# A change to a kernel

A Trainium2 kernel in raw Bass. Each change is traced through the code before it is run; then its result is given, and at the end why.

## The inputs

From the reference program:

~~~python
D_MODEL = 1024
BATCH = 1
SEQ = 2048
DEPTH = 1
DEC_BATCH = 8
DEC_SEQ = 8
PAST_LEN = 16384
PAGE_SIZE = 128
HEAD_DIM = D_MODEL // 16
M_HEADS = 6
G_HEADS = 6
H_HEADS = 4
M_W = M_HEADS * HEAD_DIM
G_W = G_HEADS * HEAD_DIM
H_W = H_HEADS * HEAD_DIM
D_MIX = M_W + G_W + H_W
CONV_W = 4
D_FF = 4 * D_MODEL
CHUNK = 64
EPS = 1e-6
SPLITS = (M_W, M_W, M_W, M_W, M_HEADS, M_HEADS,
          3 * G_W, G_W, G_HEADS, G_HEADS,
          H_W, H_W, H_W, H_W)
P_IN = 4 * M_W + 2 * M_HEADS + 4 * G_W + 2 * G_HEADS + 4 * H_W
kernel_name = 'hybrid_mlstm_gdn_hgrn2_step'
F32 = jnp.float32
_drawn_inputs = setup_inputs
def setup_inputs(seed: int = 0) -> dict:
    key = jax.random.key(seed)
    ks = jax.random.split(key, 32)
    def nrm(k, shape, s):
        return jax.random.normal(k, shape, F32) * s
    def gain(k, shape):
        return 1.0 + 0.02 * jax.random.normal(k, shape, F32)
    dt = jnp.exp(jax.random.uniform(ks[19], (DEPTH, G_HEADS), F32, math.log(1e-3), math.log(1e-1)))
    return {
        'x_prompt': nrm(ks[0], (BATCH, SEQ, D_MODEL), 1.0),
        'x_sample': nrm(ks[1], (DEC_BATCH, DEC_SEQ, D_MODEL), 1.0),
        'state_mlstm_C': nrm(ks[2], (DEPTH, DEC_BATCH, M_HEADS, HEAD_DIM, HEAD_DIM), 0.1),
        'state_mlstm_n': nrm(ks[3], (DEPTH, DEC_BATCH, M_HEADS, HEAD_DIM), 0.1),
        'state_mlstm_m': nrm(ks[4], (DEPTH, DEC_BATCH, M_HEADS), 1.0),
        'state_gdn_S': nrm(ks[5], (DEPTH, DEC_BATCH, G_HEADS, HEAD_DIM, HEAD_DIM), 0.1),
        'state_gdn_conv': nrm(ks[6], (DEPTH, DEC_BATCH, CONV_W - 1, 3 * G_W), 1.0),
        'state_hgrn_S': nrm(ks[7], (DEPTH, DEC_BATCH, H_HEADS, HEAD_DIM, HEAD_DIM), 0.5),
        'c_prompt': nrm(ks[8], (BATCH, D_MODEL), 1.0),
        'c_sample': nrm(ks[9], (DEC_BATCH, D_MODEL), 1.0),
        'w_ada': nrm(ks[10], (DEPTH, D_MODEL, 6 * D_MODEL), 0.5 * D_MODEL ** -0.5),
        'b_ada': nrm(ks[11], (DEPTH, 6 * D_MODEL), 0.02),
        'norm_pre_mix': gain(ks[12], (DEPTH, D_MODEL)),
        'norm_post_mix': gain(ks[13], (DEPTH, D_MODEL)),
        'w_in': nrm(ks[14], (DEPTH, D_MODEL, P_IN), D_MODEL ** -0.5),
        'b_in': nrm(ks[15], (DEPTH, P_IN), 0.02),
        'mlstm_f_bias': jnp.linspace(3.0, 6.0, M_HEADS, dtype=F32)[None, :] + nrm(ks[16], (DEPTH, M_HEADS), 0.1),
        'gdn_conv_w': nrm(ks[17], (DEPTH, CONV_W, 3 * G_W), CONV_W ** -0.5),
        'gdn_A_log': jnp.log(jax.random.uniform(ks[18], (DEPTH, G_HEADS), F32, 1.0, 16.0)),
        'gdn_dt_bias': dt + jnp.log(-jnp.expm1(-dt)),
        'hgrn_lb_logits': nrm(ks[20], (DEPTH, H_W), 0.1),
        'mix_out_norm': gain(ks[21], (DEPTH, D_MIX)),
        'w_out': nrm(ks[22], (DEPTH, D_MIX, D_MODEL), D_MIX ** -0.5),
        'norm_pre_ffn': gain(ks[23], (DEPTH, D_MODEL)),
        'norm_post_ffn': gain(ks[24], (DEPTH, D_MODEL)),
        'w_ff1': nrm(ks[25], (DEPTH, D_MODEL, D_FF), D_MODEL ** -0.5),
        'w_ff2': nrm(ks[26], (DEPTH, D_FF, D_MODEL), D_FF ** -0.5),
    }
def setup_inputs(seed=0):
    import zlib
    import numpy as np
    out = dict(_drawn_inputs(seed))
    spreads = {}
    factors = {'norm_post_mix': 16.912,
     'mix_out_norm': 6.033,
     'norm_pre_ffn': 70.814,
     'norm_post_ffn': 88.898}
    for name, (base, spread) in spreads.items():
        noise = np.random.default_rng([zlib.crc32(name.encode()), seed]).standard_normal(out[name].shape)
        drawn = base * np.exp(spread * noise) if base else spread * noise
        out[name] = __import__('jax').numpy.asarray(drawn.astype(out[name].dtype))
    for name, factor in factors.items():
        out[name] = (out[name] * factor).astype(out[name].dtype)
    return out
~~~

## The kernel

This version passes the check below. Parts that the changes do not touch are left out, as marked.

~~~python
from contextlib import ExitStack
import numpy as np
import concourse.bass as bass
from concourse import mybir
F32 = mybir.dt.float32
F32R = mybir.dt.float32r
ALU = mybir.AluOpType
ACT = mybir.ActivationFunctionType
AX = mybir.AxisListType
P = 128
D = 1024
KT = D // P
# ... lines 13 to 15 left out
TILES = SEQ // P
# ... lines 17 to 81 left out
def prologue(nc, d, keep, hi, lo, c9):
    with ExitStack() as ctx:
        sb = lambda n, s, t=F32: ctx.enter_context(nc.sbuf_tensor("pro_" + n, s, t))
        S = Sems(nc, ctx, "pro_")
        T = TILES + 1
# ... lines 87 to 99 left out
        x_in, wa_in = ([S(f"{n}{u}") for u in range(4)] for n in ("x_in", "wa_in"))
# ... lines 101 to 108 left out
        def _(sp):
            def load_x(t):
# ... lines 111 to 113 left out
                sp.dma_start(x[0:n, u, :], d["x"][t * P:t * P + n, :]).then_inc(x_in[u], 16)
# ... lines 115 to 134 left out
            for t in range(3, T):
# ... lines 136 to 138 left out
        def _(pe):
# ... lines 140 to 174 left out
            for t in range(2, T):
                turn(t)
        @block.scalar
        def _(act):
# ... lines 179 to 182 left out
            def scale(t):
                n, u = rows(t), t % 4
                st = stat[0:n, u]
                act.wait_ge(x_in[u], 16 * (t // 4) + 16)
# ... lines 187 to 192 left out
                act.activation(x[0:n, u, :], x[0:n, u, :], ACT.Copy, scale=st[:, 2:3]).then_inc(scaled, 1)
            def split(t):
                n, u = rows(t), t % 2
                act.wait_ge(modded, t + 1 if t < TILES else t + 2)
                act.activation(hi[:, :, t * P:t * P + n], h[:, u, :, 0:n], ACT.Copy).then_inc(hi_ready, 1)
# ... lines 198 to 200 left out
            for t in range(T):
                split(t)
                if t + 4 < T:
                    scale(t + 4)
        @block.vector
        def _(dve):
# ... lines 207 to 247 left out
            for t in range(T):
# ... lines 249 to 251 left out
            split(T - 1)
# ... lines 253 to 257 left out
def project_in(nc, d, keep, hi, lo):
    with ExitStack() as ctx:
        sb = lambda n, s, t=F32: ctx.enter_context(nc.sbuf_tensor("pin_" + n, s, t))
        S = Sems(nc, ctx, "pin_")
# ... lines 262 to 368 left out
        def _(act):
            def split(p):
# ... lines 371 to 373 left out
                act.activation(whi[:, p % 2], w[:, p % 2], ACT.Copy).then_inc(whi_ready, 1)
# ... lines 375 to 552 left out
def gates(nc, d, keep, c9):
    with ExitStack() as ctx:
        sb = lambda n, s, t=F32: ctx.enter_context(nc.sbuf_tensor("gat_" + n, s, t))
        S = Sems(nc, ctx, "gat_")
# ... lines 557 to 627 left out
        def _(dve):
# ... lines 629 to 637 left out
            def running(v, out, src, op, initial, second):
                for b in range(v["seqs"]):
                    at = slice(b * v["len"], (b + 1) * v["len"])
                    ins = dve.tensor_tensor_scan(out[:, 0, at], second[0:v["rows"], 0:v["len"]] if second is not None
# ... lines 642 to 746 left out
def mixers(nc, d, keep, sample):
    with ExitStack() as ctx:
        pre = "smp_" if sample else "mix_"
        sb = lambda n, s, t=F32: ctx.enter_context(nc.sbuf_tensor(pre + n, s, t))
        S = Sems(nc, ctx, pre)
# ... lines 752 to 834 left out
        def _(sp):
# ... lines 836 to 859 left out
            if sample:
# ... lines 861 to 867 left out
                for oc in range(4):
                    sp.dma_start(keep["wr"][:, oc].rearrange("p k c -> p (k c)"), d["w_unit"][0, oc]).then_inc(keep["w_in"][oc], 16)
# ... lines 870 to 891 left out
        def _(pe):
# ... lines 893 to 904 left out
            def body(t, u, r, first, last):
# ... lines 906 to 924 left out
                def step(what, i):
# ... lines 926 to 950 left out
                    elif what == "mlstm":
# ... lines 952 to 957 left out
                        W = HD + 1
                        for h in range(MH):
                            par, j = h // 3, h % 3
                            pe.matmul(pa[:, par, j * W:(j + 1) * W], pm[:, h, :], v1[:, h, :], start=True, stop=True)
                        for j in range(3):
                            for b in range(NB if sample else 1):
                                for par in range(2):
                                    o = pa[:, par, (3 + j) * W:(4 + j) * W]
# ... lines 966 to 1086 left out
        def _(act):
# ... lines 1088 to 1109 left out
            def body(t, u, r, first, last):
                v = lambda n, c: t * n + c
                def step(what, i):
                    if what == "turn":
                        act.wait_ge(S("turned"), v(2, 2))
                        act.activation(hm(v1[:])[:, :, :, 0:HD], tok(pa, 3), ACT.Copy).then_inc(S("tok_a"), 1)
                        act.activation(hv[:].rearrange("p h c -> p (h c)"), pa[:, 1, 2 * P:4 * P], ACT.Copy
                                       ).then_inc(S("tok_a"), 1)
                    elif what == "hgrn":
                        act.wait_ge(S("ho"), v(1, 1))
                        act.activation(ym(y[:, Y_H:16, :]), pv(pd, HD, n=2), ACT.Copy).then_inc(S("y_h"), 1)
                        act.activation(kd[:].rearrange("p h c -> p (h c)"), pd[:, 0, P:3 * P], ACT.Copy).then_inc(S("kd"), 1)
                if not first:
                    finish(t - 1, 1 - u, r)
                if not sample:
                    act.wait_ge(S("lt"), v(1, 1))
                    act.activation(ltr[:], lt[:], ACT.Copy).then_inc(S("ltr"), 1)
                for l in range(halvings):
                    if l:
                        act.wait_ge(S("m1"), v(halvings, l + 1))
                        if l < BLOCKY:
                            act.activation(hm(m1[:, 0:MH]), pv(pb, P), ACT.Copy).then_inc(S("m1_copy"), 1)
                        else:
                            for rows, cols in corners(l):
                                ins = act.activation(hm(m1_of(l)[rows, 0:MH, cols]), pv(pb, P)[rows, :, :, cols], ACT.Copy)
# ... lines 1135 to 1144 left out
                act.activation(hm(vn[:]), pv(pb, HD), ACT.Copy).then_inc(S("vn"), 1)
# ... lines 1146 to 1228 left out
        def _(dve):
# ... lines 1230 to 1308 left out
            def body(t, u, r, first, last):
# ... lines 1310 to 1326 left out
                def step(what, i):
# ... lines 1328 to 1342 left out
                    elif what == "mlstm":
# ... lines 1344 to 1347 left out
                        W = HD + 1
                        then(dve.tensor_tensor(hm(num[:]), pv(pa, W, 3 * W), colh(u, Q_WI, W), ALU.mult))
                        ins = dve.tensor_tensor(hm(num[:]), hm(num[:]), pv(pa, W), ALU.add)
# ... lines 1351 to 1358 left out
                        if not sample:
                            then(dve.tensor_tensor(cm[:], cm[:], dc[u][:, 0, :].unsqueeze(2).broadcast_to([P, 3, W]), ALU.mult))
# ... lines 1361 to 1474 left out
def prompt_mixers(nc, d, keep):
    with ExitStack() as ctx:
        sb = lambda n, s, t=F32: ctx.enter_context(nc.sbuf_tensor("mix_" + n, s, t))
        S = Sems(nc, ctx, "mix_")
# ... lines 1479 to 1515 left out
        W = HD + 1
# ... lines 1517 to 1598 left out
        def _(pe):
            pe.wait_ge(S("const_in"), const_n)
            pe.wait_ge(S("consts"), CONSTS)
            def body(t, u, r, first=False, last=False, tail=False):
# ... lines 1603 to 1629 left out
                def mlstm():
# ... lines 1631 to 1634 left out
                    for h in range(MH):
                        par, j = h // 3, h % 3
                        pe.matmul(pd[:, par, j * W:(j + 1) * W], pm[:, h, :], v1[:, h, :], start=True, stop=True)
                    for h in HEADS_BY_PAIR:
                        par, j = h // 3, h % 3
                        mm = pe.matmul(pd[:, par, (3 + j) * W:(4 + j) * W], G[half(par), A_MQ + j, :], cm[half(par), j, :],
# ... lines 1641 to 1677 left out
                def mlstm_state():
                    for h in range(MH):
                        par, j = h // 3, h % 3
                        mm = pe.matmul(pc[half(par), 0, 3 * HD + j * W:3 * HD + (j + 1) * W], kw[:, h, :], v1[:, h, :],
# ... lines 1682 to 1806 left out
        def _(act):
# ... lines 1808 to 1823 left out
            def body(t, u, r, first=False, last=False, tail=False):
                v = lambda n, c: t * n + c
                b = lambda n, c: t * n + c - n
                def copy(l):
                    act.wait_ge(S("m1"), v(LEVELS, l + 1))
                    src = pv(product_in(l), P)
                    if l < BLOCKY:
                        act.activation(hm(m1[:, 0:MH]), src, ACT.Copy).then_inc(S("m1_copy"), 1)
                        return
                    for rows, cols in corners(l):
                        ins = act.activation(hm(m1_of(l)[rows, 0:MH, cols]), src[rows, :, :, cols], ACT.Copy)
                    ins.then_inc(S("m1_copy"), 1)
                def inverse(l):
                    act.wait_ge(*((S("u"), v(U, 2 * l - 1)) if l else (S("m1"), v(LEVELS, 1))))
                    act.activation(hm(x[:, 0:MH]), pv(update_in(l) if l else pb, P), ACT.Copy).then_inc(S("x"), 1)
                if not first:
                    for j, src in enumerate((pc, pd)):
                        act.wait_ge(S("round"), b(2, j + 1))
                        act.wait_ge(S("masked"), b(4, 2 * j + 2))
                        act.activation(ps[half(0), j:HH:2, half(1)], src[half(0), :, FAR], ACT.Copy).then_inc(S("far_read"), 1)
# ... lines 1844 to 1847 left out
                if not first:
                    act.wait_ge(S("masked"), b(4, 4))
                    for at in diagonal:
                        ins = act.activation(ps[at, :, at], near[at], ACT.Copy)
                    ins.then_inc(S("summed"), 1)
                    act.wait_ge(S("xr"), b(1, 1))
                    act.activation(vn[:], six_of(pc, 0), ACT.Copy).then_inc(S("vn"), 1)
                if not tail:
                    copy(1)
                    act.wait_ge(S("lt"), v(1, 1))
                    act.activation(ltr[:], lt[:], ACT.Copy, scale=-1.0).then_inc(S("ltr"), 1)
                if not first:
                    act.wait_ge(S("ho"), b(1, 1))
                    act.activation(ym(y[:, Y_H:16, :]), pv(pd, HD, n=2), ACT.Copy).then_inc(S("y_h"), 1)
                    act.activation(kd[:].rearrange("p h c -> p (h c)"), pd[:, 0, P:3 * P], ACT.Copy).then_inc(S("kd"), 1)
# ... lines 1863 to 1887 left out
                if not tail:
# ... lines 1889 to 1894 left out
                    act.activation(hm(v1[:])[:, :, :, 0:HD], tok(pd, 3), ACT.Copy).then_inc(S("tok_a"), 1)
                    act.activation(hv[:].rearrange("p h c -> p (h c)"), pd[:, 1, 2 * P:4 * P], ACT.Copy).then_inc(S("tok_a"), 1)
                    copy(6)
                    act.wait_ge(S("lx"), v(1, 1))
                    act.activation(hm(wn[:]), pv(pa, P), ACT.Copy, scale=-1.0).then_inc(S("w"), 1)
                    act.wait_ge(S("wx"), v(1, 1))
                    act.activation(hm(xf[:]), pv(pb, P), ACT.Copy).then_inc(S("xf"), 1)
# ... lines 1902 to 1955 left out
        def _(dve):
# ... lines 1957 to 1993 left out
            def body(t, u, r, first=False, last=False, tail=False):
# ... lines 1995 to 2042 left out
                if not first:
# ... lines 2044 to 2050 left out
                    then(dve.tensor_tensor(hm(num[:]), pv(pd, W, 3 * W), colh(t - 1, Q_WI, W), ALU.mult))
                    dve.tensor_tensor(hm(num[:]), hm(num[:]), pv(pd, W), ALU.add).then_inc(S("num"), 1)
# ... lines 2053 to 2085 left out
                if not first:
# ... lines 2087 to 2092 left out
                    for j in range(3):
                        ins = dve.scalar_tensor_tensor(cm[:, j, :], cm[:, j, :], dl[:, 0, j:j + 1],
                                                       pc[:, 0, 3 * HD + j * W:3 * HD + (j + 1) * W], ALU.mult, ALU.add)
# ... lines 2096 to 2117 left out
                                      ).then_inc(S("gated"), 1)
                if not tail:
                    dve.wait_ge(S("qk_g"), v(1, 1))
                    dve.tensor_tensor(hm(at_[:]), pv(pd, P), hm(ex[u][:, :, 1, :]), ALU.mult).then_inc(S("attn"), 1)
                    mask(pc, 0, v(2, 1))
                assert count[0] < STEPS
                dve.tensor_copy(den[:, 0, 2:3], den[:, 1, 2:3]).then_inc(S("step"), STEPS - count[0])
            tiles(body)
            dve.wait_ge(S("gs"), TILES + 1)
            dve.wait_ge(S("cm"), TILES + 1)
            dve.wait_ge(S("hs"), TILES + 1)
            dve.tensor_copy(den[:, 0, 3:4], den[:, 1, 3:4]).then_inc(S("states"), 3)
TB = 3
FB = [list(range(at, min(at + TB, TILES + 1))) for at in range(0, TILES + 1, TB)]
FN = [P * (len(b) if b[-1] < TILES else len(b)) for b in FB]
J = DFF // P
ROWN = [P] * TILES + [SAMP]
def rsqrt_refine(dve, refined, steps, ss, v, r):
    done = refined(steps)
    dve.tensor_scalar(v, ss, 1.0 / D, EPS, ALU.mult, ALU.add).then_inc(done, 1)
    dve.wait_ge(done, steps[0] + 1)
    dve.scalar_tensor_tensor(v, r, v, r, ALU.mult, ALU.mult).then_inc(done, 1)
    dve.wait_ge(done, steps[0] + 2)
    dve.tensor_scalar(v, v, -0.5, 1.5, ALU.mult, ALU.add).then_inc(done, 1)
    dve.wait_ge(done, steps[0] + 3)
    dve.tensor_tensor(r, r, v, ALU.mult).then_inc(done, 1)
    dve.wait_ge(done, steps[0] + 4)
    steps[0] += 4
def out_project(nc, d, keep):
    with ExitStack() as ctx:
        sb = lambda n, s, t=F32: ctx.enter_context(nc.sbuf_tensor("op_" + n, s, t))
        S = Sems(nc, ctx, "op_")
        T = TILES + 1
        wr, w_in = keep["wr"], keep["w_in"]
        w_hi, w_lo = (sb(n, [P, KT, KT, P], F32R) for n in ("w_hi", "w_lo"))
        yr = sb("yr", [P, 4, KT, P])
        y_hi, y_lo = (sb(n, [P, 2, KT, P], F32R) for n in ("y_hi", "y_lo"))
# ... lines 2155 to 2168 stand in the diff
                           "x_done", "x_sum", "x_log", "x_rstd", "x_refined", "xs_ready", "turned", "h_mod", "h_shift",
                           "h_hi", "h_lo", "refined", "pad"))
        block = ctx.enter_context(nc.Block())
        @block.sync
        def _(sp):
            def load_y(t):
                if t >= 4:
                    sp.wait_ge(y_lo_ready, t - 3)
                sp.dma_start(yr[:, t % 4, :, 0:ROWN[t]], d["yT"][t] if t < TILES else d["yT_s"]).then_inc(y_in[t % 4], 16)
            def load_x(t):
                n, u = ROWN[t], t % 3
                if t >= 3:
                    sp.wait_ge(x_out[u], (t // 3) * 16)
                    sp.wait_ge(xs_ready, t - 2)
                sp.dma_start(x[0:n, u, :], d["x"][t * P:t * P + n, :]).then_inc(x_in[u], 16)
            def weights(oc):
                sp.wait_ge(w_lo_ready, oc - 3)
                sp.dma_start(wr[:, oc % 4].rearrange("p k c -> p (k c)"), d["w_unit"][0, oc]).then_inc(w_in[oc % 4], 16)
            def save_x(t):
                n, u = ROWN[t], t % 3
                sp.wait_ge(x_done, t + 1)
                sp.dma_start(d["x1"][t * P:t * P + n, :], x[0:n, u, :]).then_inc(x_out[u], 16)
            def save_h(t):
                u = t % 2
                sp.wait_ge(h_lo_ready, t + 1)
                hi, lo = (keep["h0_hi"][:, t].bitcast(F32), keep["h0_lo"][:, t].bitcast(F32)) if t < TB else (d["h"][t, 0], d["h"][t, 1])
                sp.dma_start(hi, h_hi[:, u].bitcast(F32)).then_inc(h_out[u], 16)
                sp.dma_start(lo, h_lo[:, u].bitcast(F32)).then_inc(h_out[u], 16)
            def ff_weights():
                sp.wait_ge(w_lo_ready, KT)
                for c in range(4):
                    sp.dma_start(wr[:, c].rearrange("p k c -> p (k c)"), d["w_unit"][1, c]).then_inc(keep["w1_in"][c], 16)
            load_y(0)
            load_y(1)
            load_x(0)
            for oc in range(4, KT):
                weights(oc)
            load_y(2)
            load_x(1)
            for t in range(T):
                if t == 6:
                    ff_weights()
                if t + 3 < T:
                    load_y(t + 3)
                if t + 2 < T:
                    load_x(t + 2)
                if t >= 2:
                    save_h(t - 2)
                save_x(t)
            save_h(T - 2)
# ... lines 2219 to 2226 stand in the diff
                n, u = ROWN[t], t % 2
                pe.wait_ge(y_lo_ready, t + 1)
                if t >= 2:
                    pe.wait_ge(gated, t - 1)
                for half in range(2):
                    if t == 0:
                        pe.wait_ge(w_lo_ready, 4 * half + 4)
                    cols = slice(4 * half, 4 * half + 4)
                    dst = ps[0:n, u, half, :].rearrange("p (o c) -> p o c", c=P)
                    for k in range(KT):
                        pe.matmul(dst, y_hi[:, u, k, 0:n], w_hi[:, k, cols, :], start=(k == 0), stop=False)
                        pe.matmul(dst, y_hi[:, u, k, 0:n], w_lo[:, k, cols, :], start=False, stop=False)
                        mm = pe.matmul(dst, y_lo[:, u, k, 0:n], w_hi[:, k, cols, :], start=False, stop=(k == KT - 1))
                mm.then_inc(product, 1)
            def turn(t):
                n, u = ROWN[t], t % 2
                pe.wait_ge(xs_ready, t + 1)
                if t >= 2:
                    pe.wait_ge(h_mod, t - 1)
                for k in range(KT):
                    mm = pe.transpose(th[:, u, k, 0:n], xs[0:n, u, k * P:(k + 1) * P], keep["ident"][0:n, 0:n])
                mm.then_inc(turned, 1)
            for t in range(T):
                main(t)
                if t >= 1:
                    turn(t - 1)
            turn(T - 1)
        @block.scalar
        def _(act):
            act.preload_act_table_set(LN_EXP)
            act.dma_start(gate_p[:], d["gates"][NB:NB + 1, 0, :].broadcast_to([P, D])).then_inc(gate_in, 16)
            for b in range(NB):
                act.dma_start(gate_s[b * NT:(b + 1) * NT, :], d["gates"][b:b + 1, 0, :].broadcast_to([NT, D])).then_inc(gate_in, 16)
            def w_split(oc):
                act.wait_ge(w_in[oc % 4], 16 * (oc // 4) + 16)
                act.activation(w_hi[:, :, oc, :], wr[:, oc % 4], ACT.Copy).then_inc(w_hi_ready, 1)
            def y_split(t):
                n, u = ROWN[t], t % 2
                act.wait_ge(y_in[t % 4], 16 * (t // 4) + 16)
                if t >= 2:
                    act.wait_ge(product, t - 1)
                act.activation(y_hi[:, u, :, 0:n], yr[:, t % 4, :, 0:n], ACT.Copy).then_inc(y_hi_ready, 1)
# ... lines 2269 to 2272 left out
                act.activation(junk[0:n, :], ps[0:n, u].rearrange("p a c -> p (a c)"), ACT.Square, accum_out=st[:, 0:1]
                               ).then_inc(y_sum, 1)
                act.wait_ge(y_sum, t + 1)
                act.activation(st[:, 1:2], st[:, 0:1], ACT.Ln, scale=1.0 / D, bias=keep["eps"][0:n, :]).then_inc(y_log, 1)
                act.wait_ge(y_log, t + 1)
                act.activation(st[:, 2:3], st[:, 1:2], ACT.Exp, scale=-0.5).then_inc(y_rstd, 1)
            def x_stat(t):
                n, u = ROWN[t], t % 2
                st = stat[0:n, u]
                act.wait_ge(x_done, t + 1)
                act.activation(junk[0:n, :], x[0:n, t % 3, :], ACT.Square, accum_out=st[:, 3:4]).then_inc(x_sum, 1)
                act.wait_ge(x_sum, t + 1)
                act.activation(st[:, 4:5], st[:, 3:4], ACT.Ln, scale=1.0 / D, bias=keep["eps"][0:n, :]).then_inc(x_log, 1)
                act.wait_ge(x_log, t + 1)
                act.activation(st[:, 5:6], st[:, 4:5], ACT.Exp, scale=-0.5).then_inc(x_rstd, 1)
            def x_scale(t):
                n, u = ROWN[t], t % 2
                act.wait_ge(x_refined, t + 1)
                if t >= 2:
                    act.wait_ge(turned, t - 1)
                act.activation(xs[0:n, u, :], x[0:n, t % 3, :], ACT.Copy, scale=stat[0:n, u, 5:6]).then_inc(xs_ready, 1)
            def h_split(t):
                n, u = ROWN[t], t % 2
                act.wait_ge(h_shift, t + 1)
                if t >= 2:
                    act.wait_ge(h_out[u], 32 * (t // 2))
                act.activation(h_hi[:, u, :, 0:n], ht[:, u, :, 0:n], ACT.Copy).then_inc(h_hi_ready, 1)
            for oc in range(4):
                w_split(oc)
            y_split(0)
            for oc in range(4, KT):
                w_split(oc)
            y_split(1)
            for t in range(T):
                y_stat(t)
                if t + 2 < T:
                    y_split(t + 2)
                x_stat(t)
# ... lines 2311 to 2316 stand in the diff
            steps = [0]
            def refine(n, u, at):
                rsqrt_refine(dve, lambda _: refined, steps, *(stat[0:n, u, at + k:at + k + 1] for k in range(3)))
            def w_split(oc):
                dve.wait_ge(w_hi_ready, oc + 1)
                dve.tensor_tensor(w_lo[:, :, oc, :], wr[:, oc % 4], w_hi[:, :, oc, :].bitcast(F32), ALU.subtract
                                  ).then_inc(w_lo_ready, 1)
            def y_split(t):
                n, u = ROWN[t], t % 2
                dve.wait_ge(y_hi_ready, t + 1)
                dve.tensor_tensor(y_lo[:, u, :, 0:n], yr[:, t % 4, :, 0:n], y_hi[:, u, :, 0:n].bitcast(F32), ALU.subtract
                                  ).then_inc(y_lo_ready, 1)
            def h_split(t):
                n, u = ROWN[t], t % 2
                dve.wait_ge(h_hi_ready, t + 1)
                if n < P:
                    dve.wait_ge(pad, 2)
                dve.tensor_tensor(h_lo[:, u, :, 0:n], ht[:, u, :, 0:n], h_hi[:, u, :, 0:n].bitcast(F32), ALU.subtract
                                  ).then_inc(h_lo_ready, 1)
            def residual(t):
                n, u = ROWN[t], t % 2
                dve.wait_ge(y_rstd, t + 1)
                refine(n, u, 0)
                gate = gate_p if n == P else gate_s
                if t >= 1:
                    dve.wait_ge(x_done, t)
                dve.scalar_tensor_tensor(tmp[0:n, :], ps[0:n, u].rearrange("p a c -> p (a c)"), stat[0:n, u, 2:3],
                                         gate[0:n, :], ALU.mult, ALU.mult).then_inc(gated, 1)
                xt = x[0:n, t % 3, :]
                dve.wait_ge(x_in[t % 3], 16 * (t // 3) + 16)
                dve.wait_ge(gated, t + 1)
                dve.tensor_tensor(xt, xt, tmp[0:n, :], ALU.add).then_inc(x_done, 1)
            def modulate(t):
                n, u = ROWN[t], t % 2
                if n == P:
                    a, b = (keep[m][:, :, NB:NB + 1].broadcast_to([P, KT, P]) for m in ("A2", "B2"))
                    out, src = ht[:, u], th[:, u]
# ... lines 2354 to 2359 left out
                dve.tensor_tensor(out, src, a, ALU.mult).then_inc(h_mod, 1)
                dve.wait_ge(h_mod, t + 1)
                dve.tensor_tensor(out, out, b, ALU.add).then_inc(h_shift, 1)
            def rescale(t):
                n, u = ROWN[t], t % 2
                dve.wait_ge(x_rstd, t + 1)
                refine(n, u, 3)
                dve.tensor_copy(tmp[0:n, 0:1], stat[0:n, u, 0:1]).then_inc(x_refined, 1)
            for oc in range(4):
                w_split(oc)
            y_split(0)
            for oc in range(4, KT):
                w_split(oc)
            y_split(1)
            dve.wait_ge(gate_in, 16 * (NB + 1))
            for t in range(T):
                residual(t)
                if t == T - 1:
                    u = t % 2
                    dve.wait_ge(h_out[u], 32 * (t // 2))
                    dve.memset(h_hi[:, u, :, SAMP:P].bitcast(F32), 0.0).then_inc(pad, 1)
                    dve.memset(h_lo[:, u, :, SAMP:P].bitcast(F32), 0.0).then_inc(pad, 1)
                if t >= 1:
                    modulate(t - 1)
                rescale(t)
                if t + 2 < T:
                    y_split(t + 2)
                if t >= 1:
                    h_split(t - 1)
            modulate(T - 1)
            h_split(T - 1)
def feed_forward(nc, d, keep):
    with ExitStack() as ctx:
        sb = lambda n, s, t=F32: ctx.enter_context(nc.sbuf_tensor("ff_" + n, s, t))
        S = Sems(nc, ctx, "ff_")
        NBLK = len(FB)
        C = NBLK * J
# ... lines 2397 to 2403 stand in the diff
        tmp = sb("tmp", [P, TB, D])
        junk = sb("junk", [P, D])
        gate_p = sb("gate_p", [P, D])
        gate_s = sb("gate_s", [SAMP, D])
        stat = sb("stat", [P, TB, 3])
# ... lines 2409 to 2417 stand in the diff
        @block.sync
        def _(sp):
            def load_h(b):
                u = b % 2
                if b >= 2:
                    sp.wait_ge(first, (b - 1) * J)
                for i, t in enumerate(FB[b]):
                    sp.dma_start(h_hi[u][:, i].bitcast(F32), d["h"][t, 0]).then_inc(h_in[u], 16)
                    sp.dma_start(h_lo[u][:, i].bitcast(F32), d["h"][t, 1]).then_inc(h_in[u], 16)
            def load_x(b):
                if b:
                    sp.wait_ge(x_out, 16 * rows_before(b))
                for i, t in enumerate(FB[b]):
                    n = ROWN[t]
                    sp.dma_start(x[0:n, i, :], d["x1"][t * P:t * P + n, :]).then_inc(x_in, 16)
            def save_x(b):
                for i, t in enumerate(FB[b]):
                    n = ROWN[t]
                    sp.wait_ge(x_done, rows_before(b) + i + 1)
                    sp.dma_start(d["y"][t * P:t * P + n, :], x[0:n, i, :]).then_inc(x_out, 16)
            def load_w1(c):
                j = c % J
                if c >= 4:
                    sp.wait_ge(w1_lo_ready, c - 3)
                sp.dma_start(w1[:, c % 4].rearrange("p k c -> p (k c)"), d["w_unit"][1 + 2 * (j // 8), j % 8]
                             ).then_inc(w1_in[c % 4], 16)
            def load_w2(four):
                j = 4 * four % J
                if four >= 2:
                    sp.wait_ge(w2_lo_ready, 4 * four - 4)
                src = d["w_unit"][2 + 2 * (j // 8)][:, :, (j % 8) * P:(j % 8 + 4) * P].rearrange("o p c -> p o c")
                sp.dma_start(w2[:, four % 2].rearrange("p o k c -> p o (k c)"), src).then_inc(w2_in[four % 2], 16)
# ... lines 2450 to 2455 stand in the diff
                    load_w1(c + 4)
                if c % 4 == 3 and c + 5 < C:
                    load_w2(c // 4 + 2)
                if j == 8 and b + 1 < NBLK:
                    load_h(b + 1)
                if j == 8 and b:
                    save_x(b - 1)
                if j == 20 and b:
                    load_x(b)
            save_x(NBLK - 1)
            sp.wait_ge(x_out, 16 * (TILES + 1))
        @block.tensor
        def _(pe):
            def ff1(c):
                b, j = divmod(c, J)
                u, n, nt = c % 2, FN[b], len(FB[b])
                if j == 0 and b:
                    pe.wait_ge(h_in[b % 2], 32 * sum(len(FB[i]) for i in range(2 - b % 2, b + 1, 2)))
                pe.wait_ge(w1_lo_ready, c + 1)
                if c >= 2:
                    pe.wait_ge(relued, c - 1)
                dst = p1[:, u, 0:n].rearrange("p (t c) -> p t c", c=P)
                for k in range(KT):
                    hi, lo = h_hi[b % 2][:, 0:nt, k, :], h_lo[b % 2][:, 0:nt, k, :]
                    pe.matmul(dst, w1_hi[:, u, k], hi, start=(k == 0), stop=False)
                    pe.matmul(dst, w1_hi[:, u, k], lo, start=False, stop=False)
                    mm = pe.matmul(dst, w1_lo[:, u, k], hi, start=False, stop=(k == KT - 1))
                mm.then_inc(first, 1)
            def ff2(c):
                b, j = divmod(c, J)
                u = c % 2
                pe.wait_ge(f_lo_ready, c + 1)
                pe.wait_ge(w2_lo_ready, c + 1)
                for i, t in enumerate(FB[b]):
                    n = ROWN[t]
                    if j == 0 and b:
                        pe.wait_ge(gated, rows_before(b - 1) + min(i + 1, len(FB[b - 1])))
                    cols = slice(i * P, i * P + n)
                    for half in range(2):
                        dst = p2[0:n, i, half, :].rearrange("p (o c) -> p o c", c=P)
                        ocs = slice(4 * half, 4 * half + 4)
                        pe.matmul(dst, f_hi[:, u, cols], w2_hi[:, u, ocs, :], start=(j == 0), stop=False)
                        pe.matmul(dst, f_hi[:, u, cols], w2_lo[:, u, ocs, :], start=False, stop=False)
                        mm = pe.matmul(dst, f_lo[:, u, cols], w2_hi[:, u, ocs, :], start=False, stop=(j == J - 1))
                    mm.then_inc(second, 1)
# ... lines 2501 to 2506 left out
                ff2(c)
        before = lambda c: rows_before(c // J) * J + (c % J) * len(FB[c // J])
        @block.scalar
        def _(act):
            act.preload_act_table_set(LN_EXP)
            act.dma_start(gate_p[:], d["gates"][NB:NB + 1, 1, :].broadcast_to([P, D])).then_inc(gate_in, 16)
            for b in range(NB):
                act.dma_start(gate_s[b * NT:(b + 1) * NT, :], d["gates"][b:b + 1, 1, :].broadcast_to([NT, D])).then_inc(gate_in, 16)
            def split1(c):
                act.wait_ge(w1_in[c % 4], 16 * (c // 4) + 16)
                if c >= 2:
                    act.wait_ge(first, c - 1)
                act.activation(w1_hi[:, c % 2], w1[:, c % 4], ACT.Copy).then_inc(w1_hi_ready, 1)
            def split2(c):
                four = c // 4
                act.wait_ge(w2_in[four % 2], 16 * (four // 2) + 16)
                if c >= 2:
                    act.wait_ge(second, before(c - 1))
                act.activation(w2_hi[:, c % 2], w2[:, four % 2, :, c % 4, :], ACT.Copy).then_inc(w2_hi_ready, 1)
            def part(c):
                n, u = FN[c // J], c % 2
                act.wait_ge(first, c + 1)
                if c >= 2:
                    act.wait_ge(squared, c - 1)
                    act.wait_ge(f_hi_ready, c - 1)
                act.activation(relu[:, u, 0:n], p1[:, u, 0:n], ACT.Relu).then_inc(relued, 1)
                act.wait_ge(relued, c + 1)
                if c >= 2:
                    act.wait_ge(second, before(c - 1))
                act.activation(f_hi[:, u, 0:n], relu[:, u, 0:n], ACT.Square).then_inc(f_hi_ready, 1)
            def norm(b):
                for i, t in enumerate(FB[b]):
                    n, m = ROWN[t], rows_before(b) + i + 1
                    st = stat[0:n, i]
                    act.wait_ge(second, before(b * J + J - 1) + i + 1)
                    act.activation(junk[0:n, :], p2[0:n, i].rearrange("p a c -> p (a c)"), ACT.Square,
                                   accum_out=st[:, 0:1]).then_inc(y_sum, 1)
                    act.wait_ge(y_sum, m)
# ... lines 2545 to 2552 stand in the diff
                if c + 2 < C:
                    split1(c + 2)
                if c % J == 0 and c:
                    norm(c // J - 1)
                if c + 1 < C:
                    split2(c + 1)
            norm(NBLK - 1)
        @block.vector
        def _(dve):
            steps = [0]
            def split1(c):
                dve.wait_ge(w1_hi_ready, c + 1)
                if c >= 2:
                    dve.wait_ge(first, c - 1)
                dve.tensor_tensor(w1_lo[:, c % 2], w1[:, c % 4], w1_hi[:, c % 2].bitcast(F32), ALU.subtract
                                  ).then_inc(w1_lo_ready, 1)
            def split2(c):
                dve.wait_ge(w2_hi_ready, c + 1)
                dve.tensor_tensor(w2_lo[:, c % 2], w2[:, (c // 4) % 2, :, c % 4, :], w2_hi[:, c % 2].bitcast(F32),
                                  ALU.subtract).then_inc(w2_lo_ready, 1)
            def part(c):
                n, u = FN[c // J], c % 2
                dve.wait_ge(relued, c + 1)
                if c >= 2:
                    dve.wait_ge(f_lo_ready, c - 1)
                dve.tensor_tensor(sq[:, u, 0:n], relu[:, u, 0:n], relu[:, u, 0:n], ALU.mult).then_inc(squared, 1)
                dve.wait_ge(squared, c + 1)
                dve.wait_ge(f_hi_ready, c + 1)
                dve.tensor_tensor(f_lo[:, u, 0:n], sq[:, u, 0:n], f_hi[:, u, 0:n].bitcast(F32), ALU.subtract
                                  ).then_inc(f_lo_ready, 1)
            def scale(b):
                if b == 0:
                    dve.wait_ge(gate_in, 16 * (NB + 1))
                for i, t in enumerate(FB[b]):
                    n, m = ROWN[t], rows_before(b) + i + 1
                    dve.wait_ge(y_rstd, m)
                    rsqrt_refine(dve, lambda _: refined, steps, *(stat[0:n, i, k:k + 1] for k in range(3)))
# ... lines 2590 to 2594 left out
            def residual(b, i):
                t = FB[b][i]
                n, m = ROWN[t], rows_before(b) + i + 1
                if i == 0:
                    dve.wait_ge(x_in, 16 * rows_before(b + 1))
                dve.wait_ge(gated, m)
                dve.tensor_tensor(x[0:n, i, :], x[0:n, i, :], tmp[0:n, i, :], ALU.add).then_inc(x_done, 1)
            split1(0)
            split1(1)
            split2(0)
            for c in range(C):
                b, j = divmod(c, J)
                part(c)
                if c + 2 < C:
                    split1(c + 2)
# ... lines 2610 to 2614 left out
                    residual(b - 1, j - 1)
            scale(NBLK - 1)
            for i in range(len(FB[-1])):
                residual(NBLK - 1, i)
def program(nc, d):
    with ExitStack() as ctx:
        sb = lambda n, s, t=F32: ctx.enter_context(nc.sbuf_tensor(n, s, t))
        keep = {n: sb(n, [P, KT, ROWS_C]) for n in ("A2", "B2")}
        keep["ident"] = sb("ident", [P, P])
        c9 = sb("c9", [P, KT, 32])
        cols = sb("cols", [P, NCOLS])
        keep["cols"] = cols
        v = lambda a, n, k: cols[:, a:a + n].rearrange("p (a b) -> p a b", a=k)
        keep["zcols"] = v(16, 2 * NCOL, 2)
        keep["ogate"] = v(16 + 66, 24, 3)
        keep["qscale"] = cols[:, 106:112]
        keep["convw"] = v(112, 36, 4)
        keep["eps"] = cols[:, 150:151]
        keep["lbl"] = cols[:, 148:150]
        with ExitStack() as c2:
            sb2 = lambda n, s, t=F32: c2.enter_context(nc.sbuf_tensor(n, s, t))
            keep["A1"], keep["B1"] = sb2("A1", [P, KT, ROWS_C]), sb2("B1", [P, KT, ROWS_C])
            keep["headsum"] = sb2("headsum", [P, P])
            hi, lo = sb2("hi", [P, KT, TOK], F32R), sb2("lo", [P, KT, TOK], F32R)
            prologue(nc, d, keep, hi, lo, c9)
            project_in(nc, d, keep, hi, lo)
        keep["wr"] = sb("wr", [P, 4, KT, P])
        W = Sems(nc, ctx, "w_")
        keep["w_in"] = [W(f"in{u}") for u in range(4)]
        with ExitStack() as c2:
            sb2 = lambda n, s, t=F32: c2.enter_context(nc.sbuf_tensor(n, s, t))
            keep["cols_p"] = sb2("cols_p", [P, NQ, TILES * MH])
            keep["cols_s"] = sb2("cols_s", [SAMP, NQ, MH])
            gates(nc, d, keep, c9)
            prompt_mixers(nc, d, keep)
            mixers(nc, d, keep, True)
        d["h"] = nc.dram_tensor("tmp_h", (TILES + 1, 2, P, KT, P), F32, kind="Internal").ap()
# ... lines 2652 to 2657 stand in the diff
    f = np.ascontiguousarray
    a = {n: np.asarray(v) for n, v in i.items()}
    z = lambda *s: np.zeros(s, np.float32)
    square = lambda w, n: w.reshape(KT, P, n, P).transpose(2, 1, 0, 3)
    c = np.concatenate([np.repeat(a["c_sample"], NT, axis=0), a["c_prompt"]])
    order = in_order()
    w_in = np.concatenate([a["w_in"][0], z(D, 1)], axis=1)[:, order]
    b_in = np.concatenate([a["b_in"][0], z(1)])[order]
    scale = np.ones((P, NCOL), np.float32)
    scale[:, 1 + R_MK:1 + R_MV] = HD ** -0.5
    n = a["mix_out_norm"][0]
    gate = np.stack([np.tile(np.array([0] * 3 + [1] * 5, np.float32), (P, 1)),
                     np.tile(np.array([1] * 3 + [0] * 5, np.float32), (P, 1)), n.reshape(8, P).T], 1)
    convw = a["gdn_conv_w"][0].reshape(CONV, 9, P).transpose(2, 0, 1)
    qscale = np.tile(np.array([HD ** -0.5] * 3 + [1.0] * 3, np.float32), (P, 1))
    cols = np.concatenate([a["norm_pre_mix"][0].reshape(KT, P).T, a["norm_pre_ffn"][0].reshape(KT, P).T, scale,
                           b_in.reshape(NCOL, P).T, gate.reshape(P, 24), qscale, convw.reshape(P, 36),
                           a["hgrn_lb_logits"][0].reshape(2, P).T, np.full((P, 1), EPS, np.float32)], axis=1)
    hist = a["state_gdn_conv"][0].reshape(NB, CONV - 1, 9, P).transpose(2, 3, 0, 1)
    ff1 = square(a["w_ff1"][0], DFF // P).reshape(4, 8, P, KT, P)
    ff2 = a["w_ff2"][0].reshape(4, KT, P, 8, P).transpose(0, 3, 2, 1, 4)
    units = np.concatenate([square(a["w_out"][0], 8)[None], np.stack([ff1, ff2], 1).reshape(8, 8, P, KT, P)])
    gcol = np.stack([a[n][0][HEADS] for n in ("mlstm_f_bias", "gdn_A_log", "gdn_dt_bias")], 1)
    o = {
        "gcol_p": np.tile(gcol, (TILES, 1)), "gcol_s": gcol, "m0": a["state_mlstm_m"][0].T[HEADS],
        "x": np.concatenate([a["x_prompt"][0], a["x_sample"].reshape(SAMP, D)]),
        "cT": c.T.reshape(KT, P, MODROWS).transpose(1, 0, 2),
        "w_ada": a["w_ada"][0].reshape(KT, P, ADA_CHUNKS, ADA_CHUNK).transpose(2, 1, 0, 3),
        "b_ada": a["b_ada"], "norm_post_mix": a["norm_post_mix"], "norm_post_ffn": a["norm_post_ffn"],
        "cols": cols, "ident": np.eye(P, dtype=np.float32),
        "headsum": np.kron(np.eye(P // HD), np.ones((HD, HD))).astype(np.float32),
        "w_in": square(w_in, NCOL), "hist": hist, "w_unit": units.reshape(9, 8, P, D),
    }
    s, t = np.arange(P)[:, None], np.arange(P)[None, :]
    pairs = [s == t] + [(s // n == t // n) & (s % n < n // 2) & (t % n >= n // 2) for n in (2 << l for l in range(LEVELS))]
    same = (s // NT == t // NT) & (s < SAMP) & (t < SAMP)
    o["level"] = np.stack(pairs, 1).astype(np.float32)
# ... lines 2695 to 2697 left out
    o["one_t"], o["one_s"] = np.broadcast_to(seq, (P, NB, P)), seq.T
# ... lines 2699 to 2712 left out
def give_back(o):
# ... lines 2714 to 2718 left out
    return tuple(f(a) for a in (
# ... lines 2720 to 2722 left out
        sample(o["o_s_cm"], 3), sample(o["o_s_nm"], 3)[..., 0], o["s_m"][where].T.reshape(1, NB, MH),
# ... lines 2724 to 2739 left out
~~~

## The check

Each version is built for the chip and then run in the instruction-level simulator with its race detector on. The run must end, and the outputs must be finite and agree with the reference within bounds. A version can fail by a data race, a semaphore race, a deadlock, NaN or inf, wrong values, a read of memory that it has not written, or a refusal by the build. The simulator fills memory that was never written with NaN and refuses most reads of bytes that still belong to an earlier tile.

## Change 1, to the kernel above

~~~diff
--- before.py
+++ after.py
@@ -2155,14 +2155,13 @@
         x, xs = (sb(n, [P, k, D]) for n, k in (("x", 3), ("xs", 2)))
         tmp, junk = (sb(n, [P, D]) for n in ("tmp", "junk"))
         ht = sb("ht", [P, 2, KT, P])
-        h_hi, h_lo = (sb(n, [P, 2, KT, P], F32R) for n in ("h_hi", "h_lo"))
+        h_hi, h_lo, h_out = keep["h_hi"], keep["h_lo"], keep["h_out"]
         gate_p = sb("gate_p", [P, D])
         gate_s = sb("gate_s", [SAMP, D])
         stat = sb("stat", [P, 2, 6])
         ps = ctx.enter_context(nc.psum_tensor("op_ps", [P, 2, 2, 512], F32))
         th = ctx.enter_context(nc.psum_tensor("op_th", [P, 2, KT, P], F32))
-        y_in, x_in, h_out, x_out = ([S(f"{n}{u}") for u in range(k)] for n, k in
-                                          (("y_in", 4), ("x_in", 3), ("h_out", 2), ("x_out", 3)))
+        y_in, x_in, x_out = ([S(f"{n}{u}") for u in range(k)] for n, k in (("y_in", 4), ("x_in", 3), ("x_out", 3)))
         (gate_in, w_hi_ready, w_lo_ready, y_hi_ready, y_lo_ready, product, y_sum, y_log, y_rstd, gated, x_done, x_sum,
          x_log, x_rstd, x_refined, xs_ready, turned, h_mod, h_shift, h_hi_ready, h_lo_ready, refined, pad) = (
             S(n) for n in ("gate_in", "w_hi", "w_lo", "y_hi", "y_lo", "product", "y_sum", "y_log", "y_rstd", "gated",
@@ -2219,8 +2218,6 @@
             save_h(T - 1)
             for u in range(3):
                 sp.wait_ge(x_out[u], 16 * ((T + 2 - u) // 3))
-            for u in range(2):
-                sp.wait_ge(h_out[u], 32 * ((T + 1 - u) // 2))
         @block.tensor
         def _(pe):
             def main(t):
@@ -2311,6 +2308,10 @@
                 if t >= 1:
                     h_split(t - 1)
                 x_scale(t)
+                if t == T - 2:
+                    for c in range(2):
+                        act.wait_ge(keep["w1_in"][c], 16)
+                        act.activation(keep["w1_hi"][:, c], wr[:, c], ACT.Copy).then_inc(keep["w1_hi_ready"], 1)
             h_split(T - 1)
         @block.vector
         def _(dve):
@@ -2397,7 +2398,8 @@
         h_hi, h_lo = ([keep["h0_" + n], sb("h1_" + n, [P, TB, KT, P], F32R)] for n in ("hi", "lo"))
         w1, w1_in = keep["wr"], keep["w1_in"]
         w2 = sb("w2", [P, 2, KT, 4, P])
-        w1_hi, w1_lo, w2_hi, w2_lo = (sb(n, [P, 2, KT, P], F32R) for n in ("w1_hi", "w1_lo", "w2_hi", "w2_lo"))
+        w1_lo, w2_hi, w2_lo = (sb(n, [P, 2, KT, P], F32R) for n in ("w1_lo", "w2_hi", "w2_lo"))
+        w1_hi, w1_hi_ready = keep["w1_hi"], keep["w1_hi_ready"]
         relu, sq = (sb(n, [P, 2, TB * P]) for n in ("relu", "sq"))
         f_hi, f_lo = (sb(n, [P, 2, TB * P], F32R) for n in ("f_hi", "f_lo"))
         x = sb("x", [P, TB, D])
@@ -2409,9 +2411,9 @@
         p1 = ctx.enter_context(nc.psum_tensor("ff_p1", [P, 2, 512], F32))
         p2 = ctx.enter_context(nc.psum_tensor("ff_p2", [P, TB, 2, 512], F32))
         h_in, w2_in = ([S(f"{n}{u}") for u in range(k)] for n, k in (("h_in", 2), ("w2_in", 2)))
-        (gate_in, x_in, x_out, w1_hi_ready, w1_lo_ready, w2_hi_ready, w2_lo_ready, first, second, relued, squared,
+        (gate_in, x_in, x_out, w1_lo_ready, w2_hi_ready, w2_lo_ready, first, second, relued, squared,
          f_hi_ready, f_lo_ready, y_sum, y_log, y_rstd, refined, gated, x_done) = (
-            S(n) for n in ("gate_in", "x_in", "x_out", "w1_hi", "w1_lo", "w2_hi", "w2_lo", "first", "second", "relued",
+            S(n) for n in ("gate_in", "x_in", "x_out", "w1_lo", "w2_hi", "w2_lo", "first", "second", "relued",
                            "squared", "f_hi", "f_lo", "y_sum", "y_log", "y_rstd", "refined", "gated", "x_done"))
         rows_before = lambda b: sum(len(FB[i]) for i in range(b))
         block = ctx.enter_context(nc.Block())
@@ -2450,6 +2452,8 @@
             load_w2(0)
             load_x(0)
             load_w2(1)
+            for u in range(2):
+                sp.wait_ge(keep["h_out"][u], 32 * ((TILES + 2 - u) // 2))
             for c in range(C):
                 b, j = divmod(c, J)
                 if c + 4 < C:
@@ -2545,8 +2549,6 @@
                     act.activation(st[:, 1:2], st[:, 0:1], ACT.Ln, scale=1.0 / D, bias=keep["eps"][0:n, :]).then_inc(y_log, 1)
                     act.wait_ge(y_log, m)
                     act.activation(st[:, 2:3], st[:, 1:2], ACT.Exp, scale=-0.5).then_inc(y_rstd, 1)
-            split1(0)
-            split1(1)
             split2(0)
             for c in range(C):
                 part(c)
@@ -2652,6 +2654,10 @@
         d["x1"] = nc.dram_tensor("tmp_x1", (TOK, D), F32, kind="Internal").ap()
         keep["w1_in"] = [W(f"w1_in{u}") for u in range(4)]
         keep["h0_hi"], keep["h0_lo"] = (sb(n, [P, TB, KT, P], F32R) for n in ("h0_hi", "h0_lo"))
+        keep["h_out"] = [W(f"h_out{u}") for u in range(2)]
+        keep["w1_hi_ready"] = W("w1_hi_ready")
+        for n in ("h_hi", "h_lo", "w1_hi"):
+            keep[n] = sb(n, [P, 2, KT, P], F32R)
         out_project(nc, d, keep)
         feed_forward(nc, d, keep)
 def lay_out(i):
~~~

### Trace

1. The hunks in order.
 - out_project allocations: `h_hi, h_lo, h_out` now come from `keep`, and the local `h_out` semaphores go.
 - out_project sync tail: both `h_out` waits are removed.
 - out_project scalar loop: at `t == T - 2` two waits on `keep["w1_in"][c]` and two copies `wr[:, c]` into `keep["w1_hi"][:, c]`, each incrementing `w1_hi_ready`.
 - feed_forward allocations: `w1_hi` and `w1_hi_ready` come from `keep`; the local semaphore `w1_hi` goes.
 - feed_forward sync: two `h_out` waits after `load_w2(1)`.
 - feed_forward scalar: `split1(0)` and `split1(1)` are removed.
 - program: two `h_out` semaphores, `w1_hi_ready`, and three tensors `[P, 2, KT, P]` are created before out_project.

2. Space, in bytes per partition. Each moved tensor is 2*8*128*4 = 8192. Program scope: A2 and B2 are 288 each if ROWS_C is 9 (column `NB` is the prompt), ident 512, c9 1024, cols 151*4 = 604, so 2716. Then wr 16384, h0_hi and h0_lo 24576, and the new three 24576: 68252.
 - out_project: w_hi and w_lo 65536, yr 16384, y_hi and y_lo 16384, x 12288, xs 8192, tmp and junk 8192, ht 8192, gate_p and gate_s 8192, stat 48: 143408. Total 211660.
 - feed_forward: h1 pair 24576, w2 32768, three splits 24576, relu and sq 6144, f pair 6144, x and tmp 24576, junk and gates 12288, stat 36: 131108. Total 199360.
 The Trainium skill's SBUF page gives 224 KiB active less 16 KiB of descriptor scratch, about 208 KiB. out_project leaves about 1,200 bytes. Alignment rounding of cols and stat takes at most a few tens of bytes. The definition of ROWS_C is left out, so the sum rests on 9. It fits, narrowly.

3. Is the tail of `h_out` covered? T = 17. Slot 0 takes tiles 0, 2, ..., 16: nine saves, each two DMAs of 16, 288. Slot 1 takes 1, ..., 15: eight saves, 256. The new wait is `32 * ((TILES + 2 - u) // 2)`: u=0 gives 32*9 = 288, u=1 gives 32*8 = 256. These are the exact final counts, so no smaller mixture of increments meets them.

4. Do the last saves outlive their memory? `save_h(15)` and `save_h(16)` may be in flight when out_project's context closes. They read `keep["h_hi"]` and `keep["h_lo"]`, which live in program's context, so feed_forward's tensors cannot take those addresses. The semaphores belong to `W`, also of program scope. The destination for t >= 3 is `d["h"][t]`, a DRAM tensor.

5. Who reads `d["h"]`? Only `load_h(b)`, issued by SP. The first is `load_h(1)` at c = 8 (`j == 8 and b + 1 < NBLK`), inside the loop and behind the two new waits on the same queue. `load_h(5)` reads tiles 15 and 16, also behind them. A DMA issued after the full semaphore count has arrived sees the landed data, so this read is ordered.

6. Who orders block 0? `ff1(0)` on PE waits `h_in` only when `j == 0 and b`, so it reads `h0_hi` and `h0_lo` with no DMA wait of its own; they are filled by `save_h(0)` to `save_h(2)`. Did the removed waits alone cover this? `h_split(t)` on ACT waits `h_out[u] >= 32 * (t // 2)`. For t = 3: `h_out[1] >= 32`, save 1 landed. For t = 4: `h_out[0] >= 64`, saves 0 and 2 landed. At t = 16 it waits 256. Can those counts be met by a later save? `save_h(t + 2)` needs `h_lo_ready`, which follows `h_split(t + 2)` and hence the same wait, so saves of one slot do not overlap. ACT therefore has seen all three saves complete before out_project's block ends, and PE's feed_forward work begins after that block. The removed waits are not needed for block 0.

7. The new ACT copies. `ff_weights` on SP runs at t == 6 after `w_lo_ready >= KT`, so `wr` has been read by both splitters, and it increments `w1_in[c]` by 16 for c = 0..3. ACT waits 16 for c = 0, 1 at t = 15. Nothing else raises `w1_in[c]` until `load_w1(4)` in feed_forward, so value 16 means that one DMA. Could SP depend on ACT here? SP reaches t == 6 before its t = 15 work, and its waits up to there concern tiles earlier than ACT's position at t = 15, so no cycle. The operands are SBUF to SBUF F32R with `ACT.Copy`, as in `w_split`. `w1_hi[:, 0:2]` has no other user in out_project.

8. Counts of `w1_hi_ready`. After out_project it is 2. DVE `split1(0)` waits 1 and `split1(1)` waits 2; both read `wr[:, c]` and `w1_hi[:, c]`, written under the same names in step 7. ACT `split1(2)`, after `part(0)`, raises it to 3, and DVE `split1(2)` waits 3. Last, c = C - 1 = 191: ACT has raised it to 192 and DVE waits 192. ACT is the only incrementer and runs in order.

9. Slot reuse. ACT `split1(2)` overwrites `w1_hi[:, 0]` after `first >= 1`; PE's `ff1(0)` came after `w1_lo_ready >= 1`, which comes after DVE's read of that slot. `load_w1(4)` overwrites `wr` slot 0 after `w1_lo_ready >= 1`, which follows ACT's copy through `w1_hi_ready`.

10. Does removing `split1(0)` and `split1(1)` stall the start? ACT begins with `split2(0)`, waiting `w2_in[0] >= 16`, issued by `load_w2(0)` before SP's `h_out` waits. `part(0)` waits `first >= 1`: PE needs `w1_lo_ready >= 1`, DVE needs `w1_hi_ready >= 1`, already 2. SP's `h_out` waits depend only on DMAs already issued. The chain moves.

11. The pad memsets still wait `h_out[0] >= 256` before clearing columns 64 to 127 of slot 0, and `save_h(16)` ships the whole slot afterwards through `h_lo_ready >= 17`. Moving the buffer leaves that order in place.

12. Weighing. The riskiest new access is PE's first read of `h0_hi` without the removed tail waits; ACT's `act.wait_ge(h_out[u], 32 * (t // 2))` closes it. The in-flight saves close through program-scope buffers and the new SP waits. What remains is out_project's narrow space margin of about 1,200 bytes, positive by the sum. The forecast is that the version passes.

Verdict before the run: it passes the check (chance of passing: 84 in 100).

### Result

The version passed the check. It also gave the right result on a Trainium2 chip.

## Why change 1 passed

A near version failed with a data race:

~~~text
RaceCondition: Single-core race (core 0)
READ(wr) without proper synchronization with prior op WRITE(wr) that updates w_w1_in0 to 32, but this READ only waited on w_w1_in0 >= 16 since its last clear or decrement (529 increments before that are not counted). The prior op is SDMA packets on HWDGE queue of SP (qSPDynamicHW) engines 0,1,2,3,4,5,6,7,8,9,10,11,12,13,14,15 (#437 on engine 0).
Prior Instruction I-19807 :  SP DMACopy wait:S[ff_w1_lo]>=1 out=[dt.float32@wr_set:[[4096, 128], [1, 1024]]] in=[dt.float32@in_w_unit_set+1572864:[[1024, 128], [1, 1024]]] queue=qSPDynamicHW mode=Copy oob_is_err=True cce_op=AluOpType.bypass single_packet=False ant_dge_precooked=True  update:S[w_w1_in0]+=16
[cut]
~~~

From that version to this one:

~~~diff
--- before.py
+++ after.py
@@ -2550,6 +2550,4 @@
                     act.wait_ge(y_log, m)
                     act.activation(st[:, 2:3], st[:, 1:2], ACT.Exp, scale=-0.5).then_inc(y_rstd, 1)
-            split1(0)
-            split1(1)
             split2(0)
             for c in range(C):
~~~

The change moves ACT's first two copies of `w1` into out_project, where ACT raises `keep["w1_hi_ready"]` to 2, and deletes ACT's calls `split1(0)` and `split1(1)` from feed_forward; DVE's calls of the same names stay. The deletion keeps it right.

SP's `load_w1(4)` overwrites `wr[:, 0]` after `sp.wait_ge(w1_lo_ready, c - 3)`, that is 1. That wait names only DVE. It covers ACT's read because DVE's `split1(0)` first waits `w1_hi_ready` at 1, and here only ACT's copy in out_project makes that count 1.

The near version still had both calls. The count then stands at 2 when feed_forward begins, so DVE passes without ACT's second copy, raises `w1_lo_ready` to 1, and SP may refill the slot while ACT reads `w1[:, 0]` behind a wait for 16 only. The message fits: the prior write is an SP DMACopy waiting `S[ff_w1_lo]>=1`, it takes `w_w1_in0` to 32, and the reader waited 16. The message does not print the reader; likely it is ACT's leftover `split1(0)`.

Before the change both calls stood in feed_forward, but `w1_hi` was a fresh semaphore there, so DVE's count meant that same ACT copy. The rule, from the message and the code: a slot's refill must be ordered after every read of it.

The trace in hindsight. The forecast was right. Step 9 decided it: `load_w1(4)` is ordered after ACT's copy through `w1_hi_ready`, and step 8 counted that semaphore as 2 after out_project and 192 at the end. Step 12 names PE's first read of `h0_hi` as the riskiest access, whereas the near version broke at the refill that step 9 had closed.

Step 2's total rested on ROWS_C being 9, whose definition is left out; the accepted build settles that out_project fits. The pass and the chip run agree with step 6, that block 0 needs none of the removed `h_out` waits.

To carry over. When first trips of a split are hoisted into an earlier phase that shares the ready semaphore, check that the old calls are gone: a leftover copy reads a slot whose refill is ordered only through a count already reached.
